# A change to a kernel

A Trainium2 kernel in raw Bass. Each change is traced through the code before it is run; then its result is given, and at the end why.

## The inputs

From the reference program:

~~~python
D_MODEL = 1024
BATCH = 1
SEQ = 512
DEPTH = 1
MEM_LEN = 256
SSM_WIDTH = 512
SSM_GROUP = 16
SSM_GROUPS = SSM_WIDTH // SSM_GROUP
SSM_STATE = 64
SSM_DT_MIN = 1e-3
SSM_DT_MAX = 1e-1
SSM_EIG_CLIP = -1e-4
N_HEADS = 16
N_KV_HEADS = 4
HEAD_DIM = 64
GQA_GROUP = N_HEADS // N_KV_HEADS
CMP_BLOCK = 32
CMP_STRIDE = 16
CMP_HIDDEN = 256
SLC_BLOCK = 64
SLC_TOP_N = 8
WINDOW = 512
Q_BLOCK = 64
SEL_BIG = 1e9
X_HEADS = 4
X_HEAD_DIM = D_MODEL // X_HEADS
D_FF = 256 * ((8 * D_MODEL + 3 * 256 - 1) // (3 * 256))
DEEPNORM_ALPHA = (2.0 * DEPTH) ** 0.25
DEEPNORM_BETA = (8.0 * DEPTH) ** -0.25
LN_EPS = 1e-5
Q_WIDTH = N_HEADS * HEAD_DIM
KV_WIDTH = 2 * N_KV_HEADS * HEAD_DIM
IN_SPLITS = (SSM_WIDTH, Q_WIDTH, KV_WIDTH, KV_WIDTH, KV_WIDTH, 3 * N_HEADS, 2 * D_MODEL)
IN_WIDTH = sum(IN_SPLITS)
kernel_name = "hybrid_s5_nsa_deepnorm_layer"
~~~

The reference program's inputs, by name, type and shape:

~~~text
x: float32 [1, 512, 1024]
mem: float32 [1, 256, 1024]
ln_emb_g: float32 [1024]
ln_emb_b: float32 [1024]
w_in: float32 [1, 1024, 5168]
ssm_a_re: float32 [1, 32, 64]
ssm_a_im: float32 [1, 32, 64]
ssm_b_re: float32 [1, 32, 64, 16]
ssm_b_im: float32 [1, 32, 64, 16]
ssm_c_re: float32 [1, 32, 16, 64]
ssm_c_im: float32 [1, 32, 16, 64]
ssm_d: float32 [1, 512]
ssm_log_dt: float32 [1, 32]
ssm_w_glu: float32 [1, 512, 512]
ssm_b_glu: float32 [1, 512]
ssm_w_out: float32 [1, 512, 1024]
cmp_pos: float32 [1, 2, 32, 64]
cmp_w1: float32 [1, 2, 2048, 256]
cmp_b1: float32 [1, 2, 256]
cmp_w2: float32 [1, 2, 256, 64]
nsa_w_out: float32 [1, 1024, 1024]
w_out: float32 [1, 1024, 1024]
ln1_g: float32 [1, 1024]
ln1_b: float32 [1, 1024]
xattn_w_q: float32 [1, 1024, 1024]
xattn_w_kv: float32 [1, 1024, 2048]
xattn_w_o: float32 [1, 1024, 1024]
ln2_g: float32 [1, 1024]
ln2_b: float32 [1, 1024]
ffn_w_in: float32 [1, 1024, 5632]
ffn_w_out: float32 [1, 2816, 1024]
ln3_g: float32 [1, 1024]
ln3_b: float32 [1, 1024]
~~~

## The kernel

This version passes the check below. Parts that the changes do not touch are left out, as marked.

~~~python
import math
from contextlib import ExitStack
import concourse.bass as bass
from concourse import mybir
ALU = mybir.AluOpType
ACT = mybir.ActivationFunctionType
AX = mybir.AxisListType
F32 = mybir.dt.float32
F32R = mybir.dt.float32r
P = 128
D = 1024
T = 512
KT = D // P
MEM = 256
NG, GC, NS = 32, 16, 64
NGP = NG // 2
CH = 8
NCH = T // CH
NH, NKV, HD = 16, 4, 64
NCMP = 31
DFF = 2816
KF = DFF // P
XH = 4
ALPHA = 2.0 ** 0.25
EPS = 1e-5
MASKED = -1e30
MAX_FLOOR = -1e25
SLOPES = [2.0 ** (-8.0 * (h + 1) / NH) for h in range(NH)]
TWO_PI = 2 * math.pi
PI_A = 6.28125
PI_B = 0.0019340515136719
PI_C = TWO_PI - PI_A - PI_B
ROUND = 1.5 * 2.0 ** 23
C_U, C_Q, C_KVC, C_KVS, C_KVW, C_GN, C_GM = 0, 512, 1536, 2048, 2560, 3072, 3120
STAGES = [("gmixa", 4), ("u", 4), ("gmixe", 2), ("gmixb", 6), ("gmixc", 2), ("glu", 2), ("gmixd", 2), ("sso", 4), ("v", 4), ("kvc", 4), ("q", 8), ("k", 4), ("nsa", 8), ("wout", 8),
          ("xk", 8), ("xv", 8), ("xq", 8), ("xo", 8), ("fin", 2 * KF), ("fout", KF)]
BLOCKS = {}
UNITS = 4 * NH * 2
SCORE_BANKS = (0, 1, 6)
XSCORE_BANKS, XTURN = (2, 3, 0, 1), 3
LAST_ORDER = (0, 2, 4, 6, 1, 3, 5, 7)
TURN, PV = 5, 7
O_STEP = 8
CMP_SCORE, CMP_EXP, CMP_SUM, CMP_TURN, CMP_COPY = 16, 19, 21, 25, 26
FIRST_SUM, FIRST_TURN, FIRST_COPY = 2, 5, 6
def unit(u):
    return 4 * (u // 16 % 2) + u % 16 // 4, u // 2 % 2, u % 2, u // 32
_at = 0
for _n, _c in STAGES:
    BLOCKS[_n] = _at
    _at += _c
NBLOCKS = _at
def build(nc, I, out):
    KB = 1024
    BASE = 16512
    RG = 72 * KB
    RX = 104 * KB
    RC = 202 * KB
    def at(name, shape, off, dt=F32):
        return nc.alloc_sbuf_tensor_at(name, shape, dt, offset=BASE + int(off))
    wraw = [at(f"wraw{r}", [P, 1024], r * 4 * KB) for r in range(4)]
    wlo = [at(f"wlo{r}", [P, 1024], r * 4 * KB, F32R) for r in range(4)]
    whi = [at(f"whi{s}", [P, 1024], (16 + s * 4) * KB, F32R) for s in range(2)]
    hF = at("hF", [P, KT, T], 24 * KB)
    hHi = at("hHi", [P, KT, T], 40 * KB, F32R)
    hLo = at("hLo", [P, KT, T], 56 * KB, F32R)
    G = at("G", [P, 2 * KT, T], RG)
    ident = at("ident", [P, P], RC)
    mean_w = at("mean_w", [P, P], RC + 512)
    vecT = at("vecT", [P, 72], RC + 1024)
    ET = at("ET", [P, 2, 8, NGP], RC + 1536)
# ... lines 72 to 97 left out
    LP = at("LP", [P, 2, 8, NGP], RX + 89 * KB)
    LD = at("LD", [P, 2, 8, NGP], RX + 90 * KB)
    FP = at("FP", [P, 2, 8, NGP], RX + 91 * KB)
# ... lines 101 to 110 left out
    H = at("H", [P, 2, NGP, NCH + 1], RX + 48 * KB)
    Ptmp = at("Ptmp", [P, NGP, CH, GC], RX + 48 * KB)
    UT = at("UT", [P, NG, NCH], RX + 57 * KB)
# ... lines 114 to 129 left out
    VA = at("VA", [P, 4, 512], RX + 32 * KB)
# ... lines 131 to 145 left out
    mHi = at("mHi", [P, KT, T], RX, F32R)
    mLo = at("mLo", [P, KT, T], RX + 16 * KB, F32R)
    mF = [at(f"mF{i}", [P, T], RX + (32 + 2 * i) * KB) for i in range(2)]
    xc = at("xc", [P, KT, T], RX + 36 * KB)
    rstd = at("rstd", [P, T], RX + 52 * KB)
    hsum = at("hsum", [P, T], RX + 54 * KB)
    sq = at("sq", [P, KT, T], RG)
    memHi = at("memHi", [P, KT, MEM], RX + 58 * KB, F32R)
    memLo = at("memLo", [P, KT, MEM], RX + 66 * KB, F32R)
# ... lines 155 to 171 left out
    with ctx:
        def sem(name):
            return ctx.enter_context(nc.semaphore(name))
        bank = [ctx.enter_context(nc.psum_tensor(f"bank{i}", [P, 512], F32)) for i in range(8)]
        w_landed = [sem(f"w_landed{r}") for r in range(4)]
        w_hi_ready, w_lo_ready, w_used = sem("w_hi_ready"), sem("w_lo_ready"), sem("w_used")
        tile_act, tile_dve = sem("tile_act"), sem("tile_dve")
        hhi_ready, hlo_ready = sem("hhi_ready"), sem("hlo_ready")
# ... lines 180 to 216 left out
        mf_ready, mhi_ready, mlo_ready = sem("mf_ready"), sem("mhi_ready"), sem("mlo_ready")
        mu_ready, xc_ready, sq_ready, var_done, var_ready, sd_ready, nrm_ready, hf_ready = (
            sem("mu_ready"), sem("xc_ready"), sem("sq_ready"), sem("var_done"), sem("var_ready"),
            sem("sd_ready"), sem("nrm_ready"), sem("hf_ready"))
        mem_turned, memhi_ready, memlo_ready, xv_ready = (
            sem("mem_turned"), sem("memhi_ready"), sem("memlo_ready"), sem("xv_ready"))
        xs_done, xmax_ready, xexp_done, xp_ready, xt_done, xpt_ready, xo_done, xohi_ready, xolo_ready = (
            sem("xs_done"), sem("xmax_ready"), sem("xexp_done"), sem("xp_ready"), sem("xt_done"),
            sem("xpt_ready"), sem("xo_done"), sem("xohi_ready"), sem("xolo_ready"))
        sg_ready, sf_ready, shi_ready, slo_ready, fout_done = (
            sem("sg_ready"), sem("sf_ready"), sem("shi_ready"), sem("slo_ready"), sem("fout_done"))
        hsum_ready, last_ready, tok_turned, row3_landed = (
            sem("hsum_ready"), sem("last_ready"), sem("tok_turned"), sem("row3_landed"))
        var3_ready, sd3_ready, shift3_ready, norm3_done, gain3_done = (
            sem("var3_ready"), sem("sd3_ready"), sem("shift3_ready"), sem("norm3_done"), sem("gain3_done"))
        out_ready, out_stored = [sem("out_ready0"), sem("out_ready1")], sem("out_stored")
        block = ctx.enter_context(nc.Block())
        w_in, wX = I["w_in"][0], {k: I[k][0] for k in (
            "ssm_w_glu", "ssm_w_out", "nsa_w_out", "w_out", "xattn_w_q", "xattn_w_kv", "xattn_w_o",
            "ffn_w_in", "ffn_w_out")}
        def rows(w):
            return w.rearrange("(k p) n -> p k n", p=P)
        TD = {"sso": 2, "kvc": 10, "q": 14, "k": 22, "nsa": 26, "wout": 34, "xk": 42, "xq": 50, "xo": 58, "fout": 66}
        TD_END = 74
        def at_step(i, times, c):
            return c if i is None else i * times + c
        @block.sync
        def _(sp_):
            for a in range(4):
                sp_.dma_start(xtok[:, a, :], I["x"][0, a * P:(a + 1) * P, :]).then_inc(x_landed[a], 16)
            def load(c, i, dst, src):
                if i is not None or c >= 4:
                    sp_.wait_ge(w_used, at_step(i, 4, c - 3))
                for half in range(2):
                    sp_.dma_start(dst[half], src[half]).then_inc(w_landed[c % 4], 16)
            def by_k(c, src):
                nk = src.shape[1]
                dst = wraw[c % 4][:, :].rearrange("p (k n) -> p k n", k=nk)
                return [dst[:, 0:nk // 2], dst[:, nk // 2:nk]], [src[:, 0:nk // 2], src[:, nk // 2:nk]]
            def column_tile(c, i, w, c0):
                load(c, i, *by_k(c, rows(w)[:, :, bass.ds(c0, P)]))
            def row_tile(c, i, w, r0, c0):
                dst = [wraw[c % 4][:, 512 * e:512 * e + 512] for e in range(2)]
                load(c, i, dst, [w[bass.ds(r0, P), c0 + 512 * e:c0 + 512 * e + 512] for e in range(2)])
            def column_tiles(name, w, c0, tiles=None):
                b0 = BLOCKS[name]
                if tiles is None and dict(STAGES)[name] == 8:
                    with sp_.Fori(0, 2) as i:
                        for j in range(4):
                            column_tile(b0 + j, i, w, i * (4 * P) + (P * j + c0))
                else:
                    for t in tiles or range(dict(STAGES)[name]):
                        column_tile(b0 + t, None, w, P * t + c0)
            def row_tiles(name, w, c0):
                b0, count = BLOCKS[name], dict(STAGES)[name]
                with sp_.Fori(0, count // 4) as i:
                    for j in range(4):
                        row_tile(b0 + j, i, w, i * (4 * P) + P * j, c0)
                for t in range(count // 4 * 4, count):
                    row_tile(b0 + t, None, w, P * t, c0)
# ... lines 277 to 334 left out
            column_tiles("xk", wX["xattn_w_kv"], 0)
            row_tiles("xv", wX["xattn_w_kv"], D)
            column_tiles("xq", wX["xattn_w_q"], 0)
            column_tiles("xo", wX["xattn_w_o"], 0)
            with sp_.Fori(0, KF // 2) as i:
                for j in range(4):
                    column_tile(BLOCKS["fin"] + j, i, wX["ffn_w_in"], i * (2 * P) + (P * (j // 2) + DFF * (j % 2)))
# ... lines 342 to 349 left out
        def _(act):
# ... lines 351 to 357 left out
            act.dma_start(posl[:, :, :], I["cmp_pos"][0].rearrange("z (r q) d -> r z (q d)", q=2)).then_inc(
                vec_landed, 16)
            def split(c, i=None):
                act.wait_ge(w_landed[c % 4], at_step(i, 32, c // 4 * 32 + 32))
                if i is not None or c >= 2:
                    act.wait_ge(w_used, at_step(i, 4, c - 1))
                act.activation(whi[c % 2][:, :], wraw[c % 4][:, :], ACT.Copy).then_inc(w_hi_ready, 1)
            def split_ahead(name, first=0, end=None):
                b0, end = BLOCKS[name] + 1, end or dict(STAGES)[name]
                with act.Fori(first // 4, end // 4) as i:
                    for j in range(4):
                        split(b0 + j, i)
            def o_hi(a, g):
                a.wait_ge(pv_done, 16 * (g + 1))
                a.activation(hHi[:, 4 * (g % 2):4 * (g % 2) + 4, g // 2 * P:(g // 2 + 1) * P],
                             bank[4 + g % 2][:, :].rearrange("p (k n) -> p k n", k=4), ACT.Copy).then_inc(ohi_ready, 1)
            def xo_hi(a, h):
                for dt in range(2):
                    a.wait_ge(xo_done, 2 * h + dt + 1)
                    a.activation(mHi[:, 2 * h + dt, :], bank[6 + dt][:, :], ACT.Copy).then_inc(xohi_ready, 1)
            def squares(a, n):
                for m in range(KT):
                    a.wait_ge(xc_ready, KT * (n - 1) + m + 1)
                    a.activation(sq[:, m, :], xc[:, m, :], ACT.Square).then_inc(sq_ready, 1)
            def h_hi(a, n, m, col):
                a.wait_ge(nrm_ready, KT * (n - 1) + m + 1)
                a.activation(hHi[:, m, :], xc[:, m, :], ACT.Identity, scale=vecT[:, col + m:col + m + 1],
                             bias=vecT[:, col + 8 + m:col + 9 + m]).then_inc(hhi_ready, 1)
            act.wait_ge(var0_ready, 1)
            act.activation(rinv[:, :], rinv[:, :], ACT.Sqrt).then_inc(sd0_ready, 1)
# ... lines 388 to 390 left out
            for k in range(KT):
                act.wait_ge(hf0_ready, k + 1)
                act.activation(hHi[:, k, :], hF[:, k, :], ACT.Copy).then_inc(hhi_ready, 1)
            def gate_tile(b, t):
                act.wait_ge(w_used, b + 1)
                act.activation(G[:, t, :], bank[t % 2][:, :], ACT.Sigmoid).then_inc(tile_act, 1)
            split(1)
# ... lines 398 to 400 left out
            act.activation(sp["s"][:, :], sp["th"][:, :], ACT.Sin).then_inc(sin_ready, 1)
            act.activation(sp["s2"][:, :], sp["th"][:, :], ACT.Sin, scale=0.5).then_inc(sin_ready, 1)
            gate_tile(0, 0)
            for t in range(1, dict(STAGES)["gmixa"]):
# ... lines 405 to 461 left out
            def compressed_exp(qi):
                act.wait_ge(tc_ready, qi + 1)
                act.activation(Tc[:, :, :], Tc[:, :, :], ACT.Exp).then_inc(pc_ready, 1)
# ... lines 465 to 485 left out
            for stage in ("nsa", "wout"):
# ... lines 487 to 492 left out
                else:
                    for t in range(KT + 1):
                        if t < KT:
                            split(BLOCKS["nsa"] + t + 1)
                        if t >= 1:
                            act.wait_ge(mf_ready, t)
                            act.activation(mHi[:, t - 1, :], mF[(t - 1) % 2][:, :], ACT.Copy).then_inc(mhi_ready, 1)
            for t in range(6):
                split(BLOCKS["xk"] + t + 1)
            squares(act, 1)
            for t in range(6, 8):
                split(BLOCKS["xk"] + t + 1)
            act.wait_ge(var_ready, 1)
            act.activation(rstd[:, :], rstd[:, :], ACT.Sqrt).then_inc(sd_ready, 1)
            for b in range(8):
                split(BLOCKS["xv"] + b + 1)
# ... lines 509 to 511 left out
                h, qi = n // 4, n % 4
                act.wait_ge(xmax_ready, n + 1)
                if n >= 4:
                    act.wait_ge(xt_done, n - 3)
                act.activation(xP[n % 4][:, :], bank[XSCORE_BANKS[n % 4]][:, 0:MEM], ACT.Exp, bias=xmax[:, n % 4:n % 4 + 1],
                               accum_out=xsum[:, n % 4:n % 4 + 1]).then_inc(xexp_done, 1)
                if qi == 3 and h >= 1:
                    xo_hi(act, h - 1)
            xo_hi(act, XH - 1)
            split_ahead("xo")
            squares(act, 2)
            act.wait_ge(var_ready, 2)
            act.activation(rstd[:, :], rstd[:, :], ACT.Sqrt).then_inc(sd_ready, 1)
            for m in range(KT):
                h_hi(act, 2, m, 32)
            for i, name in enumerate(("ln3_g", "ln3_b")):
                act.dma_start(row3[i][:, :], I[name][0:1, :].to_broadcast([P, D])).then_inc(row3_landed, 16)
            b0 = BLOCKS["fin"]
            def gate_split(i, t):
                split(b0 + 2 * t + 1, i)
            def hidden_hi(i, t, which):
                act.wait_ge(sf_ready, i * 2 + (t + 3))
                act.activation(sHi[:, i * 2 + t, :], sF[which][:, :], ACT.Copy).then_inc(shi_ready, 1)
            def silu(i, t):
                split(b0 + 2 * t + 2, i)
                act.wait_ge(w_used, at_step(i, 4, b0 + 2 * t + 1))
                act.wait_ge(sf_ready, at_step(i, 2, t + 1))
                act.activation(sg[t][:, :], bank[2 * t][:, :], ACT.Silu).then_inc(sg_ready, 1)
            gate_split(None, 0)
            silu(None, 0)
            gate_split(None, 1)
            hidden_hi(0, 0, 0)
            silu(None, 1)
            with act.Fori(1, KF // 2) as i:
                for t in range(2):
                    gate_split(i, t)
                    hidden_hi(i, t - 1, (t - 1) % 2)
                    silu(i, t)
# ... lines 550 to 555 left out
            for a in range(4):
                act.wait_ge(shift3_ready, a + 1)
                act.activation(otok[a][:, 0:512], bank[2 * a][:, :], ACT.Identity, scale=sd3[:, a:a + 1],
                               bias=shift3[:, a:a + 1]).then_inc(norm3_done, 1)
        @block.gpsimd
        def _(pool):
            steps = [0]
            def link(ins):
                steps[0] += 1
                ins.then_inc(pool_step, 1)
                pool.wait_ge(pool_step, steps[0])
            link(pool.memset(ident[:, :], 0.0))
            pool.affine_select(out=ident[:, :], in_=ident[:, :], compare_op=ALU.not_equal, fill=1.0, base=0,
                               pattern=[[-1, P]], channel_multiplier=1).then_inc(ident_ready, 1)
            pool.memset(mean_w[:, :], 1.0 / D).then_inc(pool_const, 1)
            link(pool.iota(cdist[:, :, :], [[-P, 4], [16, 32]], base=31, channel_multiplier=-1,
                           allow_small_or_imprecise_dtypes=True))
            link(pool.affine_select(out=cdist[:, :, :], in_=cdist[:, :, :], compare_op=ALU.is_ge, fill=MASKED, base=-31,
                                    pattern=[[P, 4], [-16, 32]], channel_multiplier=1))
            def lo(c, i=None):
                pool.wait_ge(w_hi_ready, at_step(i, 4, c + 1))
                pool.tensor_tensor(wlo[c % 4][:, :], wraw[c % 4][:, :], whi[c % 2][:, :].bitcast(F32),
                                   ALU.subtract).then_inc(w_lo_ready, 1)
            def lo_range(first, end):
                with pool.Fori(0, (end - first) // 4) as i:
                    for j in range(4):
                        lo(first + j, i)
                for c in range(end - (end - first) % 4, end):
                    lo(c)
            def h_lo(m, count):
                pool.wait_ge(hhi_ready, count + m + 1)
                if count:
                    pool.wait_ge(hf_ready, count - KT + m + 1)
                pool.tensor_tensor(hLo[:, m, :], hF[:, m, :], hHi[:, m, :].bitcast(F32), ALU.subtract).then_inc(
                    hlo_ready, 1)
            lo(0)
# ... lines 592 to 604 left out
                h = 2 * m + e
                pool.wait_ge(winv_ready, u // 2 + 1)
                if u >= 4:
                    pool.wait_ge(turned, u - 3)
                pool.tensor_scalar(diag[u % 4][:, :], ident[:, :], winv[:, u // 2 % 4, e:e + 1],
                                   gates[:, qi, 3 * h + 1 + br:3 * h + 2 + br], ALU.mult, ALU.mult).then_inc(diag_ready, 1)
            lo(BLOCKS["nsa"] + 1)
            lo_range(BLOCKS["nsa"] + 2, BLOCKS["fin"])
            lo(BLOCKS["fin"])
            for m in range(KT):
                h_lo(m, 16)
            lo(BLOCKS["fin"] + 1)
            lo_range(BLOCKS["fin"] + 2, NBLOCKS)
            for a in range(4):
                pool.wait_ge(gain3_done, a + 1)
                pool.tensor_tensor(otok[a][:, 0:512], otok[a][:, 0:512], row3[1][:, 0:512], ALU.add).then_inc(
                    out_ready[0], 1)
        @block.vector
        def _(dve):
            steps = [0]
            def link(ins):
                steps[0] += 1
                ins.then_inc(dve_step, 1)
                dve.wait_ge(dve_step, steps[0])
            def tt(o, a, b, op):
                return dve.tensor_tensor(o, a, b, op)
            dve.memset(nmax[:, :], 0.0).then_inc(tile_act, 2)
            dve.memset(cmax[:, :], 0.0).then_inc(tile_dve, 2)
            dve.memset(xmax[:, :], 0.0).then_inc(sf_ready, 2)
            for h in range(NH):
# ... lines 635 to 647 left out
            link(last)
            dve.tensor_scalar(rinv[:, :], bnmv[:, :, 1], EPS, None, ALU.add).then_inc(var0_ready, 1)
            dve.wait_ge(sd0_ready, 1)
            link(dve.reciprocal(rinv[:, :], rinv[:, :]))
# ... lines 652 to 694 left out
            def cmul(dst, d0, n, a, a0, y):
                x = [a[:, ri, a0:a0 + n, :] for ri in range(2)]
                y = [part[:, None, :].to_broadcast([P, n, NGP]) for part in y]
                tt(cm[0][:, 0:n, :], x[0], y[0], ALU.mult)
                tt(cm[1][:, 0:n, :], x[1], y[1], ALU.mult)
                tt(cm[2][:, 0:n, :], x[0], y[1], ALU.mult)
                link(tt(cm[3][:, 0:n, :], x[1], y[0], ALU.mult))
                tt(dst[:, 0, d0:d0 + n, :], cm[0][:, 0:n, :], cm[1][:, 0:n, :], ALU.subtract)
                link(tt(dst[:, 1, d0:d0 + n, :], cm[2][:, 0:n, :], cm[3][:, 0:n, :], ALU.add))
            def power(t, i):
                return t[:, 0, i, :], t[:, 1, i, :]
# ... lines 706 to 778 left out
            def advance(c1, c0, n, e):
                def col(c):
                    return H[:, :, :, c:c + 8 * (n - 1) + 1:8]
                cur, prev = col(c1), col(c0)
                er = ET[:, 0, e, :][:, None, :, None].to_broadcast([P, 2, NGP, n])
                ei = ET[:, 1, e, :][:, :, None].to_broadcast([P, NGP, n])
                tt(st1[:, :, :, 0:n], prev, er, ALU.mult)
                tt(st2[:, 0, :, 0:n], prev[:, 1], ei, ALU.mult)
                link(tt(st2[:, 1, :, 0:n], prev[:, 0], ei, ALU.mult))
                link(tt(cur, cur, st1[:, :, :, 0:n], ALU.add))
                tt(cur[:, 0], cur[:, 0], st2[:, 0, :, 0:n], ALU.subtract)
                link(tt(cur[:, 1], cur[:, 1], st2[:, 1, :, 0:n], ALU.add))
# ... lines 791 to 823 left out
            def tiles_out(name, first, count):
                b0 = BLOCKS[name]
                with dve.Fori(0, count // 2) as i:
                    for s in range(2):
                        dve.wait_ge(w_used, i * 2 + (b0 + s + 1))
                        dve.tensor_copy(kqT[:, i * 2 + (first + s), :], bank[s][:, :]).then_inc(tile_dve, 1)
# ... lines 830 to 860 left out
            def o_lo(g):
                dve.wait_ge(ohi_ready, g + 1)
                dst = slice(4 * (g % 2), 4 * (g % 2) + 4), slice(g // 2 * P, (g // 2 + 1) * P)
                tt(hLo[:, dst[0], dst[1]], bank[4 + g % 2][:, :].rearrange("p (k n) -> p k n", k=4),
                   hHi[:, dst[0], dst[1]].bitcast(F32), ALU.subtract).then_inc(olo_ready, 1)
            def compressed_scores(qi):
                dve.wait_ge(cscore_done, qi + 1)
                if qi >= 1:
                    dve.wait_ge(cturned, qi)
                link(tt(Tc[:, :, :], bank[7][:, :].rearrange("p (h n) -> p h n", h=NH),
                        cdist[:, qi, None, :].to_broadcast([P, NH, 32]), ALU.add))
                link(dve.tensor_reduce(cmax[:, :], Tc[:, :, :], AX.X, ALU.max))
                link(dve.tensor_scalar(cmax[:, :], cmax[:, :], MAX_FLOOR, None, ALU.max))
                link(tt(Tc[:, :, :], Tc[:, :, :], cmax[:, :, None].to_broadcast([P, NH, 32]), ALU.subtract))
                tt(Tc[:, :, :], Tc[:, :, :], slope_row[:, :, None].to_broadcast([P, NH, 32]), ALU.mult).then_inc(
                    tc_ready, 1)
            def compressed_sums(qi):
                dve.wait_ge(pc_ready, qi + 1)
                link(dve.tensor_reduce(wcmp[:, :], Tc[:, :, :], AX.X, ALU.add))
                link(dve.tensor_scalar(wcmp[:, :], wcmp[:, :], 1e-30, None, ALU.max))
                link(dve.reciprocal(wcmp[:, :], wcmp[:, :]))
                if qi == 0:
                    dve.wait_ge(gate_ready, 1)
                link(tt(wcmp[:, :], wcmp[:, :], gates[:, qi, 0:3 * NH:3], ALU.mult))
                tt(Tc[:, :, :], Tc[:, :, :], wcmp[:, :, None].to_broadcast([P, NH, 32]), ALU.mult).then_inc(csum_ready, 1)
            def compressed_copy(qi):
                dve.wait_ge(cturned, qi + 1)
                if qi >= 2:
                    dve.wait_ge(pv_done, 32 * (qi - 1))
                dve.tensor_copy(PTc[qi % 2][:, :, :], bank[7][:, :].rearrange("p (h n) -> p h n", h=NKV)).then_inc(ptc_ready, 1)
# ... lines 891 to 944 left out
            def residual(name, n):
                b0 = BLOCKS[name]
                dve.memset(hsum[:, :], 0.0).then_inc(hsum_ready, 1)
                with dve.Fori(0, 4) as i:
                    for s in range(2):
                        dve.wait_ge(w_used, i * 2 + (b0 + s + 1))
                        dve.scalar_tensor_tensor(out=hF[:, i * 2 + s, :], in0=hF[:, i * 2 + s, :], scalar=ALPHA,
                                                 in1=bank[s][:, :], op0=ALU.mult, op1=ALU.add).then_inc(tile_dve, 1)
                        dve.wait_ge(tile_dve, i * 2 + (TD[name] + s + 1))
                        dve.wait_ge(hsum_ready, i * 2 + (9 * (n - 1) + s + 1))
                        tt(hsum[:, :], hsum[:, :], hF[:, i * 2 + s, :], ALU.add).then_inc(hsum_ready, 1)
            def centre(n):
                dve.wait_ge(mu_ready, n)
                for m in range(KT):
                    tt(xc[:, m, :], hF[:, m, :], bank[6][:, :], ALU.subtract).then_inc(xc_ready, 1)
            def scale(n, col):
                dve.wait_ge(var_done, n)
                dve.tensor_scalar(rstd[:, :], bank[7][:, :], EPS, None, ALU.add).then_inc(var_ready, 1)
                dve.wait_ge(sd_ready, n)
                link(dve.reciprocal(rstd[:, :], rstd[:, :]))
                for m in range(KT + 1):
                    if m < KT:
                        tt(xc[:, m, :], xc[:, m, :], rstd[:, :], ALU.mult).then_inc(nrm_ready, 1)
                    if m >= 1:
                        dve.wait_ge(nrm_ready, KT * (n - 1) + m)
                        dve.tensor_scalar(hF[:, m - 1, :], xc[:, m - 1, :], vecT[:, col + m - 1:col + m],
                                          vecT[:, col + 7 + m:col + 8 + m], ALU.mult, ALU.add).then_inc(hf_ready, 1)
                    if n == 1 and m >= 2:
                        stream_lo(m - 2)
                if n == 1:
                    stream_lo(KT - 1)
            def stream_lo(m):
                dve.wait_ge(hf_ready, m + 1)
                dve.wait_ge(hhi_ready, KT + m + 1)
                tt(hLo[:, m, :], hF[:, m, :], hHi[:, m, :].bitcast(F32), ALU.subtract).then_inc(hlo_ready, 1)
            residual("wout", 1)
            b0 = BLOCKS["xk"]
            def keys_out(i, s):
                dve.wait_ge(w_used, i * 2 + (b0 + s + 1))
                dve.tensor_copy(kxT[:, i * 2 + s, :], bank[s][:, 0:MEM]).then_inc(tile_dve, 1)
# ... lines 985 to 997 left out
            with dve.Fori(0, 4) as i:
                for s in range(2):
                    dve.wait_ge(w_used, i * 2 + (b0 + s + 1))
                    dve.tensor_scalar(qx[:, i * 2 + s, :], bank[s][:, :], (D // XH) ** -0.5, None, ALU.mult).then_inc(
                        tile_dve, 1)
            def xo_lo(h):
                for dt in range(2):
                    dve.wait_ge(xohi_ready, 2 * h + dt + 1)
                    tt(mLo[:, 2 * h + dt, :], bank[6 + dt][:, :], mHi[:, 2 * h + dt, :].bitcast(F32),
                       ALU.subtract).then_inc(xolo_ready, 1)
            NX = 4 * XH
            for n in range(NX + XTURN + 1):
                if n < NX:
                    dve.wait_ge(xs_done, n + 1)
                    dve.tensor_reduce(xmax[:, n % 4:n % 4 + 1], bank[XSCORE_BANKS[n % 4]][:, 0:MEM], AX.X, ALU.max,
                                      negate=True).then_inc(xmax_ready, 1)
                a = n - 1
                if 0 <= a < NX:
# ... lines 1016 to 1020 left out
                if 0 <= c < NX:
                    h, qi = c // 4, c % 4
                    dve.wait_ge(xt_done, c + 1)
                    if h >= 2:
                        dve.wait_ge(xo_done, 2 * (h - 1))
                    dve.tensor_copy(xPT[h % 2][:, :, P * qi:P * qi + P], bank[4 + c % 2][:, 0:MEM].rearrange(
                        "p (k n) -> p k n", k=2)).then_inc(xpt_ready, 1)
                if n % 4 == 3 and n >= 7:
                    xo_lo(n // 4 - 1)
            residual("xo", 2)
            centre(2)
            scale(2, 32)
            b0 = BLOCKS["fin"]
            with dve.Fori(0, KF // 2) as i:
                for t in range(2):
                    dve.wait_ge(w_used, i * 4 + (b0 + 2 * t + 2))
                    dve.wait_ge(sg_ready, i * 2 + (t + 1))
                    tt(sF[t][:, :], sg[t][:, :], bank[2 * t + 1][:, :], ALU.mult).then_inc(sf_ready, 1)
                    dve.wait_ge(shi_ready, i * 2 + (t + 1))
                    tt(sLo[:, i * 2 + t, :], sF[t][:, :], sHi[:, i * 2 + t, :].bitcast(F32), ALU.subtract).then_inc(
                        slo_ready, 1)
            for i, m in enumerate(LAST_ORDER):
                dve.wait_ge(fout_done, i + 1)
                dve.scalar_tensor_tensor(out=hF[:, m, :], in0=hF[:, m, :], scalar=ALPHA, in1=bank[m][:, :],
                                         op0=ALU.mult, op1=ALU.add).then_inc(last_ready, 1)
            dve.wait_ge(tok_turned, 1)
            for a in range(4):
                dve.bn_stats(st3[:, a, 0, :], bank[2 * a][:, :])
            for a in range(4):
                dve.wait_ge(tok_turned, a + 2)
                link(dve.bn_stats(st3[:, a, 1, :], bank[2 * a + 1][:, :]))
                link(dve.bn_aggr(mv3[:, a, :], st3[:, a, :, :]))
                dve.tensor_scalar(sd3[:, a:a + 1], mv3[:, a, 1:2], EPS, None, ALU.add).then_inc(var3_ready, 1)
            for a in range(4):
                dve.wait_ge(sd3_ready, a + 1)
# ... lines 1056 to 1059 left out
            for a in range(4):
# ... lines 1061 to 1063 left out
                dve.scalar_tensor_tensor(out=second, in0=second, scalar=sd3[:, a:a + 1], in1=row3[1][:, 512:1024],
                                         op0=ALU.mult, op1=ALU.add).then_inc(out_ready[1], 1)
                dve.wait_ge(norm3_done, a + 1)
                tt(otok[a][:, 0:512], otok[a][:, 0:512], row3[0][:, 0:512], ALU.mult).then_inc(gain3_done, 1)
        @block.tensor
        def _(pe):
            def mm(o, w, a, start, stop):
                return pe.matmul(o, w, a, start=start, stop=stop)
            def mm3(o, w_hi, w_lo, a_hi, a_lo, start, stop):
                mm(o, w_hi, a_hi, start, False)
                mm(o, w_hi, a_lo, False, False)
                return mm(o, w_lo, a_hi, False, stop)
            def tile_stage(name, a_hi, a_lo, freed, base, n=T, made=None, after_first=None):
                b0, count = BLOCKS[name], dict(STAGES)[name]
                def tile(i, t):
                    c = b0 + t
                    pe.wait_ge(w_lo_ready, at_step(i, 4, c + 1))
                    pe.wait_ge(freed, at_step(i, 4, base + t - 1))
                    for k in range(KT):
                        if made and t == 0:
                            pe.wait_ge(*made(k))
                        w = slice(P * k, P * k + P)
                        last = mm3(bank[t % 2][:, 0:n], whi[c % 2][:, w], wlo[c % 4][:, w], a_hi[:, k, :],
                                   a_lo[:, k, :], k == 0, k == KT - 1)
                    last.then_inc(w_used, 1)
                looped = count if count == 8 and not after_first else 0
                if looped:
                    with pe.Fori(0, looped // 4) as i:
                        for t in range(4):
                            tile(i, t)
                for t in range(looped, count):
                    tile(None, t)
                    if after_first and t == 1:
                        after_first()
            pe.wait_ge(ident_ready, 1)
            pe.wait_ge(vec_landed, 16 * 12)
            pe.transpose(bank[7][:, 0:72], vrows[:, :], ident[0:72, 0:72])
            pe.transpose(bank[7][0:GC, 128:128 + NG], dl[:, :], ident[0:NG, 0:NG])
            for z in range(2):
                last = pe.transpose(bank[7][:, 160 + 16 * z:176 + 16 * z], posl[:, z, :], ident[0:16, 0:16])
            last.then_inc(vec_turned, 1)
            pe.wait_ge(xn_ready, 4)
            for k in range(KT):
# ... lines 1107 to 1118 left out
            pe.wait_ge(rep_ready, 1)
            mm(bank[7][:, 0:NG], rep16[:, :, :].rearrange("p j c -> p (j c)"), dT[:, :], True, True).then_inc(dcol_done, 1)
            pe.wait_ge(c_landed, 64)
            pe.wait_ge(hf0_ready, KT)
# ... lines 1123 to 1129 left out
            for b in range(4):
                hi, lo = whi[(BLOCKS["u"] + b) % 2], wlo[(BLOCKS["u"] + b) % 4]
                pe.wait_ge(w_lo_ready, BLOCKS["u"] + b + 1)
                for kk in range(2):
                    k = 2 * b + kk
# ... lines 1135 to 1177 left out
                def y_out(gp, e):
                    return bank[2 + 2 * (q % 2) + e][64 * e:64 * e + 64, P * (gp % 4):P * (gp % 4) + P]
# ... lines 1180 to 1262 left out
            def compressed_scores(qi):
                if qi >= 1:
                    pe.wait_ge(ptc_ready, qi)
                for m in range(8):
                    last = mm(bank[7][:, 64 * m:64 * m + 64], qT[:, m, P * qi:P * qi + P], kcT[:, m // 2, :, :], True, True)
                last.then_inc(cscore_done, 1)
            def compressed_turn(qi):
                pe.wait_ge(csum_ready, qi + 1)
                for kv in range(NKV):
                    last = pe.transpose(bank[7][:, P * kv:P * kv + P], Tc[:, 4 * kv:4 * kv + 4, :].rearrange(
                        "p h n -> p (h n)"), ident[:, :])
                last.then_inc(cturned, 1)
# ... lines 1275 to 1334 left out
            tile_stage("wout", mHi, mLo, tile_dve, TD["wout"], made=lambda k: (mlo_ready, k + 1))
            def mean(n):
                pe.wait_ge(pool_const, 1)
                pe.wait_ge(hsum_ready, 9 * n)
                mm(bank[6][:, :], mean_w[:, :], hsum[:, :], True, True).then_inc(mu_ready, 1)
            def variance(n):
                for m in range(KT):
                    pe.wait_ge(sq_ready, KT * (n - 1) + m + 1)
                    last = mm(bank[7][:, :], mean_w[:, :], sq[:, m, :], m == 0, m == KT - 1)
                last.then_inc(var_done, 1)
            pe.wait_ge(memlo_ready, 4)
            tile_stage("xk", memHi, memLo, tile_dve, TD["xk"], MEM, after_first=lambda: mean(1))
            variance(1)
            for k in range(KT):
                hi, lo = whi[(BLOCKS["xv"] + k) % 2], wlo[(BLOCKS["xv"] + k) % 4]
                pe.wait_ge(w_lo_ready, BLOCKS["xv"] + k + 1)
                for a in range(2):
                    tok = slice(P * a, P * a + P)
                    for half in range(2):
                        w = slice(512 * half, 512 * half + 512)
                        last = mm3(bank[2 + 2 * a + half][:, :], memHi[:, k, tok], memLo[:, k, tok], hi[:, w],
                                   lo[:, w], k == 0, k == KT - 1)
                last.then_inc(w_used, 1)
            tile_stage("xq", hHi, hLo, tile_dve, TD["xq"], made=lambda k: (hlo_ready, KT + k + 1))
            pe.wait_ge(xv_ready, 1)
            pe.wait_ge(tile_dve, TD["xo"])
            NX = 4 * XH
            for n in range(NX + XTURN + 1):
# ... lines 1363 to 1379 left out
                if n % 4 == 3 and n >= 7:
                    h = n // 4 - 1
                    pe.wait_ge(xpt_ready, 4 * h + 4)
                    if h >= 1:
                        pe.wait_ge(xohi_ready, 2 * h)
                        pe.wait_ge(xolo_ready, 2 * h)
                    for dt in range(2):
                        for kt in range(2):
                            c0 = 256 * h + P * dt
                            last = mm(bank[6 + dt][:, :], vx[:, kt, c0:c0 + P], xPT[h % 2][:, kt, :], kt == 0, kt == 1)
                        last.then_inc(xo_done, 1)
            tile_stage("xo", mHi, mLo, tile_dve, TD["xo"], made=lambda k: (xolo_ready, k + 1))
            mean(2)
            variance(2)
            b0 = BLOCKS["fin"]
            def gate_up(i, t):
                pe.wait_ge(sf_ready, i * 2 + (t + 1))
                for s in range(2):
                    c = b0 + 2 * t + s
                    pe.wait_ge(w_lo_ready, i * 4 + (c + 1))
                    for k in range(KT):
                        if t == 0 and s == 0:
                            pe.wait_ge(hlo_ready, 2 * KT + k + 1)
                        w = slice(P * k, P * k + P)
                        last = mm3(bank[2 * t + s][:, :], whi[c % 2][:, w], wlo[c % 4][:, w], hHi[:, k, :], hLo[:, k, :],
                                   k == 0, k == KT - 1)
                    last.then_inc(w_used, 1)
            with pe.Fori(0, KF // 2) as i:
                for t in range(2):
                    gate_up(i, t)
            pe.wait_ge(slo_ready, KF)
            b0 = BLOCKS["fout"]
            def down(k, i=None):
                c = b0 + k
                pe.wait_ge(w_lo_ready, at_step(i, 4, c + 1))
                hidden = slice(k, k + 1) if i is None else bass.ds(i * 4 + k, 1)
                for m in range(KT):
                    w = slice(P * m, P * m + P)
                    last = mm3(bank[m][:, :], whi[c % 2][:, w], wlo[c % 4][:, w], sHi[:, hidden, :], sLo[:, hidden, :],
                               i is None and k == 0, False)
                last.then_inc(w_used, 1)
            down(0)
            with pe.Fori(0, (KF - 2) // 4) as i:
                for k in range(1, 5):
                    down(k, i)
            pe.wait_ge(w_lo_ready, NBLOCKS)
            hi, lo = whi[(NBLOCKS - 1) % 2], wlo[(NBLOCKS - 1) % 4]
            for m in LAST_ORDER:
                w = slice(P * m, P * m + P)
                mm3(bank[m][:, :], hi[:, w], lo[:, w], sHi[:, KF - 1, :], sLo[:, KF - 1, :], False, True).then_inc(
                    fout_done, 1)
            for m in (0, 2, 1, 3):
# ... lines 1432 to 1440 left out
_INS = ['x', 'mem', 'ln_emb_g', 'ln_emb_b', 'w_in', 'ssm_a_re', 'ssm_a_im', 'ssm_b_re', 'ssm_b_im', 'ssm_c_re',
# ... lines 1442 to 1444 left out
def kernel(**inputs):
# ... lines 1446 to 1450 left out
    for name in _INS:
        a = np.ascontiguousarray(inputs[name])
        arrays[f"in_{name}"] = a
        tensors[name] = nc.dram_tensor(f"in_{name}", a.shape, mybir.dt.from_np(a.dtype), kind="ExternalInput").ap()
    out = nc.dram_tensor("out_0", (1, T, D), F32, kind="ExternalOutput").ap()
# ... lines 1456 to 1459 left out
~~~

## The check

Each version is built for the chip and then run in the instruction-level simulator with its race detector on. The run must end, and the outputs must be finite and agree with the reference within bounds. A version can fail by a data race, a semaphore race, a deadlock, NaN or inf, wrong values, a read of memory that it has not written, or a refusal by the build. The simulator fills memory that was never written with NaN and refuses most reads of bytes that still belong to an earlier tile.

## Change 1, to the kernel above

~~~diff
--- before.py
+++ after.py
@@ -223,6 +223,9 @@
         xs_done, xmax_ready, xexp_done, xp_ready, xt_done, xpt_ready, xo_done, xohi_ready, xolo_ready = (
             sem("xs_done"), sem("xmax_ready"), sem("xexp_done"), sem("xp_ready"), sem("xt_done"),
             sem("xpt_ready"), sem("xo_done"), sem("xohi_ready"), sem("xolo_ready"))
+        half_ready, shift_ready, delta_sum, delta_ready, dsq_ready, ctr_ready = (
+            sem("half_ready"), sem("shift_ready"), sem("delta_sum"), sem("delta_ready"), sem("dsq_ready"),
+            sem("ctr_ready"))
         sg_ready, sf_ready, shi_ready, slo_ready, fout_done = (
             sem("sg_ready"), sem("sf_ready"), sem("shi_ready"), sem("slo_ready"), sem("fout_done"))
         hsum_ready, last_ready, tok_turned, row3_landed = (
@@ -367,6 +370,13 @@
                 with act.Fori(first // 4, end // 4) as i:
                     for j in range(4):
                         split(b0 + j, i)
+            def split_ahead_squares():
+                b0 = BLOCKS["xo"] + 1
+                for t in range(8):
+                    split(b0 + t)
+                    for m in {5: (0, 1, 2, 3, 4), 6: (5,), 7: (6, 7)}.get(t, ()):
+                        act.wait_ge(xc_ready, KT + m + 1)
+                        act.activation(sq[:, m, :], xc[:, m, :], ACT.Square).then_inc(sq_ready, 1)
             def o_hi(a, g):
                 a.wait_ge(pv_done, 16 * (g + 1))
                 a.activation(hHi[:, 4 * (g % 2):4 * (g % 2) + 4, g // 2 * P:(g // 2 + 1) * P],
@@ -518,12 +528,16 @@
                 if qi == 3 and h >= 1:
                     xo_hi(act, h - 1)
             xo_hi(act, XH - 1)
-            split_ahead("xo")
-            squares(act, 2)
+            split_ahead_squares()
+            act.wait_ge(delta_ready, 1)
+            act.activation(hsum[:, :], bank[5][:, :], ACT.Square).then_inc(dsq_ready, 1)
             act.wait_ge(var_ready, 2)
             act.activation(rstd[:, :], rstd[:, :], ACT.Sqrt).then_inc(sd_ready, 1)
+            split(BLOCKS["fin"] + 1)
             for m in range(KT):
                 h_hi(act, 2, m, 32)
+                act.activation(hF[:, m, :], xc[:, m, :], ACT.Identity, scale=vecT[:, 32 + m:33 + m],
+                               bias=vecT[:, 40 + m:41 + m]).then_inc(hf_ready, 1)
             for i, name in enumerate(("ln3_g", "ln3_b")):
                 act.dma_start(row3[i][:, :], I[name][0:1, :].to_broadcast([P, D])).then_inc(row3_landed, 16)
             b0 = BLOCKS["fin"]
@@ -537,7 +551,6 @@
                 act.wait_ge(w_used, at_step(i, 4, b0 + 2 * t + 1))
                 act.wait_ge(sf_ready, at_step(i, 2, t + 1))
                 act.activation(sg[t][:, :], bank[2 * t][:, :], ACT.Silu).then_inc(sg_ready, 1)
-            gate_split(None, 0)
             silu(None, 0)
             gate_split(None, 1)
             hidden_hi(0, 0, 0)
@@ -611,9 +624,9 @@
             lo(BLOCKS["nsa"] + 1)
             lo_range(BLOCKS["nsa"] + 2, BLOCKS["fin"])
             lo(BLOCKS["fin"])
+            lo(BLOCKS["fin"] + 1)
             for m in range(KT):
                 h_lo(m, 16)
-            lo(BLOCKS["fin"] + 1)
             lo_range(BLOCKS["fin"] + 2, NBLOCKS)
             for a in range(4):
                 pool.wait_ge(gain3_done, a + 1)
@@ -1027,9 +1040,47 @@
                         "p (k n) -> p k n", k=2)).then_inc(xpt_ready, 1)
                 if n % 4 == 3 and n >= 7:
                     xo_lo(n // 4 - 1)
-            residual("xo", 2)
-            centre(2)
-            scale(2, 32)
+            def shifted(m):
+                dve.scalar_tensor_tensor(out=xc[:, m, :], in0=bank[6][:, :], scalar=-2.0, in1=hF[:, m, :],
+                                         op0=ALU.mult, op1=ALU.add).then_inc(xc_ready, 1)
+            b0 = BLOCKS["xo"]
+            for t in range(KT):
+                dve.wait_ge(w_used, b0 + t + 1)
+                dve.scalar_tensor_tensor(out=hF[:, t, :], in0=hF[:, t, :], scalar=ALPHA, in1=bank[t % 2][:, :],
+                                         op0=ALU.mult, op1=ALU.add).then_inc(tile_dve, 1)
+                if t in (1, 2, 3):
+                    dve.wait_ge(tile_dve, TD["xo"] + t + 1)
+                    if t >= 2:
+                        dve.wait_ge(half_ready, t - 1)
+                    tt(hsum[:, :], hsum[:, :] if t >= 2 else hF[:, 0, :], hF[:, t, :], ALU.add).then_inc(half_ready, 1)
+                if t == 4:
+                    dve.wait_ge(shift_ready, 1)
+                    for m in range(4):
+                        shifted(m)
+                if t >= 4:
+                    dve.wait_ge(tile_dve, TD["xo"] + t + 1)
+                    shifted(t)
+                if t >= 5:
+                    dve.wait_ge(xc_ready, KT + t + 1)
+                    if t >= 6:
+                        dve.wait_ge(delta_sum, t - 5)
+                    tt(hsum[:, :], hsum[:, :] if t >= 6 else xc[:, 4, :], xc[:, t, :], ALU.add).then_inc(delta_sum, 1)
+            def recentre(m):
+                tt(xc[:, m, :], xc[:, m, :], bank[5][:, :], ALU.subtract).then_inc(ctr_ready, 1)
+            dve.wait_ge(delta_ready, 1)
+            recentre(0)
+            dve.wait_ge(var_done, 2)
+            dve.wait_ge(dsq_ready, 1)
+            dve.scalar_tensor_tensor(out=rstd[:, :], in0=bank[7][:, :], scalar=EPS, in1=hsum[:, :], op0=ALU.add,
+                                     op1=ALU.subtract).then_inc(var_ready, 1)
+            recentre(1)
+            dve.wait_ge(sd_ready, 2)
+            link(dve.reciprocal(rstd[:, :], rstd[:, :]))
+            for m in range(KT):
+                dve.wait_ge(ctr_ready, m + 1)
+                tt(xc[:, m, :], xc[:, m, :], rstd[:, :], ALU.mult).then_inc(nrm_ready, 1)
+                if m + 2 < KT:
+                    recentre(m + 2)
             b0 = BLOCKS["fin"]
             with dve.Fori(0, KF // 2) as i:
                 for t in range(2):
@@ -1073,7 +1124,7 @@
                 mm(o, w_hi, a_hi, start, False)
                 mm(o, w_hi, a_lo, False, False)
                 return mm(o, w_lo, a_hi, False, stop)
-            def tile_stage(name, a_hi, a_lo, freed, base, n=T, made=None, after_first=None):
+            def tile_stage(name, a_hi, a_lo, freed, base, n=T, made=None, after={}):
                 b0, count = BLOCKS[name], dict(STAGES)[name]
                 def tile(i, t):
                     c = b0 + t
@@ -1086,15 +1137,15 @@
                         last = mm3(bank[t % 2][:, 0:n], whi[c % 2][:, w], wlo[c % 4][:, w], a_hi[:, k, :],
                                    a_lo[:, k, :], k == 0, k == KT - 1)
                     last.then_inc(w_used, 1)
-                looped = count if count == 8 and not after_first else 0
+                looped = count if count == 8 and not after else 0
                 if looped:
                     with pe.Fori(0, looped // 4) as i:
                         for t in range(4):
                             tile(i, t)
                 for t in range(looped, count):
                     tile(None, t)
-                    if after_first and t == 1:
-                        after_first()
+                    if t in after:
+                        after[t]()
             pe.wait_ge(ident_ready, 1)
             pe.wait_ge(vec_landed, 16 * 12)
             pe.transpose(bank[7][:, 0:72], vrows[:, :], ident[0:72, 0:72])
@@ -1343,7 +1394,7 @@
                     last = mm(bank[7][:, :], mean_w[:, :], sq[:, m, :], m == 0, m == KT - 1)
                 last.then_inc(var_done, 1)
             pe.wait_ge(memlo_ready, 4)
-            tile_stage("xk", memHi, memLo, tile_dve, TD["xk"], MEM, after_first=lambda: mean(1))
+            tile_stage("xk", memHi, memLo, tile_dve, TD["xk"], MEM, after={1: lambda: mean(1)})
             variance(1)
             for k in range(KT):
                 hi, lo = whi[(BLOCKS["xv"] + k) % 2], wlo[(BLOCKS["xv"] + k) % 4]
@@ -1388,9 +1439,20 @@
                             c0 = 256 * h + P * dt
                             last = mm(bank[6 + dt][:, :], vx[:, kt, c0:c0 + P], xPT[h % 2][:, kt, :], kt == 0, kt == 1)
                         last.then_inc(xo_done, 1)
-            tile_stage("xo", mHi, mLo, tile_dve, TD["xo"], made=lambda k: (xolo_ready, k + 1))
-            mean(2)
-            variance(2)
+            def shift():
+                pe.wait_ge(half_ready, 3)
+                mm(bank[6][:, :], mean_w[:, :], hsum[:, :], True, True).then_inc(shift_ready, 1)
+            def squared(*tiles):
+                for m in tiles:
+                    pe.wait_ge(sq_ready, KT + m + 1)
+                    last = mm(bank[7][:, :], mean_w[:, :], sq[:, m, :], m == 0, m == KT - 1)
+                return last
+            tile_stage("xo", mHi, mLo, tile_dve, TD["xo"], made=lambda k: (xolo_ready, k + 1),
+                       after={4: shift, 5: lambda: squared(0, 1, 2, 3), 6: lambda: squared(4, 5),
+                              7: lambda: squared(6)})
+            pe.wait_ge(delta_sum, 3)
+            mm(bank[5][:, :], mean_w[:, :], hsum[:, :], True, True).then_inc(delta_ready, 1)
+            squared(7).then_inc(var_done, 1)
             b0 = BLOCKS["fin"]
             def gate_up(i, t):
                 pe.wait_ge(sf_ready, i * 2 + (t + 1))
@@ -1398,13 +1460,24 @@
                     c = b0 + 2 * t + s
                     pe.wait_ge(w_lo_ready, i * 4 + (c + 1))
                     for k in range(KT):
-                        if t == 0 and s == 0:
-                            pe.wait_ge(hlo_ready, 2 * KT + k + 1)
                         w = slice(P * k, P * k + P)
                         last = mm3(bank[2 * t + s][:, :], whi[c % 2][:, w], wlo[c % 4][:, w], hHi[:, k, :], hLo[:, k, :],
                                    k == 0, k == KT - 1)
                     last.then_inc(w_used, 1)
-            with pe.Fori(0, KF // 2) as i:
+            for k in range(KT):
+                w = slice(P * k, P * k + P)
+                pe.wait_ge(hhi_ready, 2 * KT + k + 1)
+                for s in range(2):
+                    pe.wait_ge(w_lo_ready, b0 + s + 1)
+                    mm(bank[s][:, :], whi[(b0 + s) % 2][:, w], hHi[:, k, :], k == 0, False)
+                    mm(bank[s][:, :], wlo[(b0 + s) % 4][:, w], hHi[:, k, :], False, False)
+            for s in range(2):
+                for k in range(KT):
+                    pe.wait_ge(hlo_ready, 2 * KT + k + 1)
+                    last = mm(bank[s][:, :], whi[(b0 + s) % 2][:, P * k:P * k + P], hLo[:, k, :], False, k == KT - 1)
+                last.then_inc(w_used, 1)
+            gate_up(0, 1)
+            with pe.Fori(1, KF // 2) as i:
                 for t in range(2):
                     gate_up(i, t)
             pe.wait_ge(slo_ready, KF)
~~~

### Trace

1. Hunks in order.
- Six semaphores are added: `half_ready`, `shift_ready`, `delta_sum`, `delta_ready`, `dsq_ready`, `ctr_ready`.
- ACT: `split_ahead_squares` replaces the looped split and `squares(act, 2)`. ACT also squares bank 5 into `hsum`, splits fin+1 earlier, and writes `hF` after each `h_hi`.
- Pool: `lo(fin+1)` moves ahead of the eight `h_lo`.
- DVE: an unrolled xo residual replaces `residual`, `centre` and `scale`. It touches `xc`, `hsum`, `rstd` and banks 0, 1, 5, 6, 7.
- PE: `after` callbacks, `shift`, `squared`, a delta matmul into bank 5, and a peeled first fin pair in banks 0 and 1.

2. Block numbers. The STAGES sums give xo = 86..93, fin = 94..137, fout = 138..159. The new splits cover 87..94, as `split_ahead` did. `split(95)` then takes the place of the deleted `gate_split(None, 0)`. Each block is still split once and in order, and `w_hi_ready` keeps its count.

3. Can the interleaved squares deadlock? At t=5, ACT does `split(92)`, which needs w_used 91 (tile 4 done). It then waits for `xc_ready` 9..13.
- DVE at t=4 needs w_used 91 and `shift_ready` 1. PE issues `shift` after tile 4 and needs `half_ready` 3, which DVE gives at t=3 after w_used 90.
- PE tile 5 (block 91) needs w_lo_ready 92. That comes from `split(91)` at ACT t=4, before the squares. It also needs tile_dve 62, given by DVE t=3.
- After tile 5, `squared(0, 1, 2, 3)` needs sq_ready 12, available from those squares.
- PE tile 6 (block 92) needs `split(92)`, already issued, and tile_dve 63 from DVE t=4. `squared(4, 5)` needs sq_ready 14. ACT `split(93)` needs w_used 92, and square 5 needs xc_ready 14 from DVE t=5, which also needs w_used 92.
- PE tile 7 (93) needs w_lo_ready 94 and tile_dve 64. `squared(6)` needs sq_ready 15. ACT `split(94)` needs w_used 93, and DVE t=6 also needs 93.
- The tail needs `delta_sum` 3 and sq_ready 16, both after w_used 94. No cycle forms.

4. `hsum` reuse. At t=1 DVE reads hF[0] and hF[1] after tile_dve 60. At t=2 and t=3 it waits for `half_ready` 1 and 2. Could t=5 overwrite `hsum` under the shift matmul? DVE waited for `shift_ready` 1 at t=4, and the matmul raises that on completion. ACT's square into `hsum` waits for `delta_ready`, raised by the matmul that reads the delta sum. DVE reads it after `dsq_ready` 1. All uses are ordered.

5. Read-after-write on DVE, which its DRAIN does not cover by the Trainium skill's VectorE page. `shifted(0..3)` follows the wait for tile_dve 62. `shifted(t)` waits for TD+t+1. The delta adds wait for xc_ready 14, 15, 16 and for `delta_sum` 1, 2. In the last loop, m=0 waits for ctr_ready 1, m=1 for 2, m=7 for 8; recentre(7) is issued at m=5. The reciprocal is linked. Each dependency has its wait.

6. Does `recentre` overwrite `xc` while ACT still squares it? `delta_ready` comes after `squared(6)` in PE order, which waited for sq_ready 15, so squares 0..6 are complete. recentre(7) comes after `var_done` 2, which needs square 7. Tile 7 is therefore safe too.

7. Arithmetic. `mean_w` holds 1/1024. Bank 6 is the first 512 features' sum over 1024, so twice it is their mean. The shifted first half sums to zero, so the sum of xc[4..7] over 1024 is the whole shifted mean. Variance is E[xc²] minus its square: `(bank7 + EPS) - hsum`. Subtracting bank 5 completes the centring. The shift is close to the mean, so cancellation is small.

8. Operands. `shifted` and the variance each take one PSUM input and one SBUF input. ACT reads PSUM and writes SBUF. Pool touches no PSUM. The new matmuls pair F32 with F32 and F32R with F32R.

9. PSUM ownership. Bank 6 and 7 readers from attention finished before xo tile 0 completed, through `xolo_ready` 8. Bank 5's turn copies finished before the last attention matmuls, which waited for `xpt_ready` 16. Bank 7 accumulates with start only at m=0 and stop at m=7; matmuls in other banks do not clear its bits.

10. Bank 5 readers. ACT runs `activation(hsum, bank[5], Square)` and DVE runs `recentre(0)`, both released by `delta_ready` 1. Nothing orders them. Is this a fault? No data hazard exists, since both only read. The Trainium skill's PSUM page, however, says that two engines reading one bank and quadrant together raise a collision on silicon. Whether the simulator's detector counts two reads is not settled by printed lines. `recentre(1)` waits for `dsq_ready`, so only this pair is exposed.

11. First fin pair. PE waits for hhi_ready 17..24, produced after DVE's reads of banks 0 and 1. It waits for w_lo_ready 95 and 96. `split(95)` precedes `h_hi` on ACT, and `lo(95)` precedes `h_lo` on Pool, so neither blocks. `split(95)` needs w_used 94, which frees whi[1]. Then hlo_ready 17..24 gates the hLo products. Each bank gets 24 matmuls, starting at k=0 and stopping at k=7. w_used reaches 95 and 96 in order. The removed sf_ready 1 wait was already met by the memset's 2. `gate_up(0, 1)` and the loop from 1 cover the other 21 pairs, and the hlo waits are satisfied by then.

12. The moved `hF` write. ACT reads `xc` after nrm_ready 9+m. Pool's `h_lo` waits for hhi_ready 17+m and hf_ready 9+m; stage 1 gave the first eight hf increments, all earlier. DVE's last residual reads `hF` behind `fout_done`, which descends from hlo_ready 24. DVE's `sF` write waits for `sg_ready`, issued on ACT after its `xc` reads, so an alias of `xc` would still be ordered.

13. Left-out lines hold the addresses of `row3`, `sHi` and the attention buffers, and most semaphore declarations. Attention reads finish before xo tile 4, so the earlier `xc` and `sq` writes meet no live reader visible here.

14. Counts, values and data ordering close throughout. The riskiest new access is the bank 5 read pair of step 10. Its data is closed by `delta_ready`, while the overlap between engines stays open. A pass is forecast, with a bank conflict as the main alternative.

Verdict before the run: it passes the check (chance of passing: 69 in 100).

### Result

The version failed with a data race.

~~~text
PsumBankConflict: PSUM bank conflict (core 0): Activation READ(bank5) and the earlier DVE READ(bank5) both use PSUM bank 5, partitions 0-31, and nothing orders them: the earlier instruction is DVE instruction #1081 and engine Activation is only synchronized with DVE instructions through #1080.
Prior Instruction I-4772 : DVE TensorTensor wait:S[delta_ready]>=1 out=[dt.float32@xc_175_set:[[4096, 128], [1, 512]]] in=[dt.float32@xc_175_set:[[4096, 128], [1, 512]], dt.float32@bank5_set:[[512, 128], [1, 512]]] op=AluOpType.subtract  update:S[ctr_ready]++1
Current Instruction I-1969 : ACT Activation wait:S[delta_ready]>=1 out=[dt.float32@hsum_177_set:[[512, 128], [1, 512]]] in=[dt.float32@bank5_set:[[512, 128], [1, 512]], 0, 1, 0] func=ActivationFunctionType.Square  update:S[dsq_ready]++1
~~~

## Trying a fix

Step 10 found this pair: `recentre(0)`, DVE instruction #1081, and ACT's `Square`, both reading bank 5 behind only `delta_ready` 1. DVE must finish waiting for `dsq_ready` 1 before `recentre(0)`; the wait stands two lines too low, so moving it adds no semaphore.

~~~diff
--- before.py
+++ after.py
@@ -1069,7 +1069,7 @@
                 tt(xc[:, m, :], xc[:, m, :], bank[5][:, :], ALU.subtract).then_inc(ctr_ready, 1)
             dve.wait_ge(delta_ready, 1)
+            dve.wait_ge(dsq_ready, 1)
             recentre(0)
             dve.wait_ge(var_done, 2)
-            dve.wait_ge(dsq_ready, 1)
             dve.scalar_tensor_tensor(out=rstd[:, :], in0=bank[7][:, :], scalar=EPS, in1=hsum[:, :], op0=ALU.add,
                                      op1=ALU.subtract).then_inc(var_ready, 1)
~~~

Every `recentre` now follows the completed `Square`, so ACT and DVE no longer share bank 5 unordered. The square needs only `delta_ready`, which no `recentre` feeds, so the earlier wait closes no cycle. No count or value changes. The first fin pair and the moved `hF` writes lie behind this fault and may hide another, as may unprinted addresses, but their printed waits order them. Chance of passing: 88 in 100.

The patched version passed the check.

The run confirms that placing the `dsq_ready` wait ahead of `recentre(0)` clears the conflict, and that the rest of the change passes the same check with it; the patched version was not run on a chip. The patch cures the fault. It gives up the overlap of `recentre(0)` with ACT's square. DVE's kept wait for `delta_ready` is now redundant, since `dsq_ready` implies it.

## Why change 1 failed

The rule that decides the case is in the Trainium skill's PSUM page, and the check enforces it: two engines may not access one bank and quadrant at the same time, reads against reads included.

Before the change nothing needed this order. `centre(2)` on DVE was the one reader of the mean in bank 6, and `scale` on DVE the one reader of the variance in bank 7, while ACT's squares read `xc` from SBUF.

A chip would be exposed too: the page reports `PSUM_COLLISION`, status 1004 and mostly wrong data for colliding ScalarE and VectorE reads. This kernel on a chip is not run.

The trace in hindsight. Step 10 found the exact pair and stated "Nothing orders them", then failed to draw the verdict. It said "No data hazard exists, since both only read". The PSUM page it cited contradicts this, because colliding readers mostly get wrong data. Step 10 also left open whether the detector counts two reads; the message shows that it does.

Step 14 repeated the error with "Its data is closed by `delta_ready`". That semaphore releases both readers together and closes only the order behind the matmul. The waits on `delta_ready` in ACT and DVE, with the wait for `dsq_ready` placed after `recentre(0)`, showed the failure before the run.

The remark in step 10 that `recentre(1)` is protected and only `recentre(0)` exposed was right; the patched version needed no more than an earlier wait. The counts in steps 3, 4, 5 and 11 stand on recount.

To carry over. When a change lets a second engine access a PSUM bank in the same 32-partition quadrant, check that completion semaphores order the two engines' accesses against each other, reads against reads included; one shared wait on the writer does not order two readers.
